# A change to a kernel

A Trainium2 kernel in raw Bass. Each change is traced through the code before it is run; then its result is given, and at the end why.

## The inputs

From the reference program:

~~~python
D_MODEL = 1024
BATCH = 1
SEQ = 512
DEPTH = 2
HEAD_DIM = 64
SWA_Q_HEADS = 8
SWA_KV_HEADS = 2
SWA_GROUP = SWA_Q_HEADS // SWA_KV_HEADS
SWA_WINDOW = 128
MOBA_HEADS = 8
MOBA_BLOCK = 256
MOBA_TOPK = 3
MOBA_Q_CHUNK = 128
HGRN_HEADS = 8
HGRN_DK = D_MODEL // HGRN_HEADS
HGRN_DV = D_MODEL // HGRN_HEADS
HGRN_WIDTH = HGRN_HEADS * HGRN_DK
HGRN_CHUNK = 64
D_FF = 2816
N_EVEN = (DEPTH + 1) // 2
N_ODD = DEPTH // 2
DEEPNORM_ALPHA = (2 * DEPTH) ** 0.25
DEEPNORM_BETA = (8 * DEPTH) ** -0.25
FFN_RES_WEIGHT = 0.5
LN_EPS = 1e-5
RMS_EPS = 1e-6
ATTN_SCALE = HEAD_DIM ** -0.5
SWA_Q_W = SWA_Q_HEADS * HEAD_DIM
SWA_KV_W = SWA_KV_HEADS * HEAD_DIM
MOBA_W = MOBA_HEADS * HEAD_DIM
EVEN_SPLITS = (SWA_Q_W, SWA_Q_W + SWA_KV_W, SWA_Q_W + 2 * SWA_KV_W,
               SWA_Q_W + 2 * SWA_KV_W + MOBA_W, SWA_Q_W + 2 * SWA_KV_W + 2 * MOBA_W)
EVEN_IN_WIDTH = SWA_Q_W + 2 * SWA_KV_W + 3 * MOBA_W
EVEN_OUT_WIDTH = SWA_Q_W + MOBA_W
_drawn_inputs = setup_inputs
def setup_inputs(seed: int = 0) -> dict:
    key = jax.random.key(seed)
    ks = jax.random.split(key, 13)
    f32 = jnp.float32
    def nrm(k, shape, scale):
        return jax.random.normal(k, shape, f32) * scale
    return {
        "x": nrm(ks[0], (BATCH, SEQ, D_MODEL), 1.0),
        "ffn_w1": nrm(ks[1], (DEPTH, 2, D_MODEL, D_FF), D_MODEL ** -0.5),
        "ffn_w3": nrm(ks[2], (DEPTH, 2, D_MODEL, D_FF), D_MODEL ** -0.5),
        "ffn_w2": nrm(ks[3], (DEPTH, 2, D_FF, D_MODEL), D_FF ** -0.5 * DEEPNORM_BETA),
        "ln_g": 1.0 + nrm(ks[4], (DEPTH, 3, D_MODEL), 0.02),
        "ln_b": nrm(ks[5], (DEPTH, 3, D_MODEL), 0.02),
        "attn_w_in": nrm(ks[6], (N_EVEN, D_MODEL, EVEN_IN_WIDTH), D_MODEL ** -0.5),
        "attn_sinks": nrm(ks[7], (N_EVEN, SWA_Q_HEADS), 1.0),
        "attn_w_out": nrm(ks[8], (N_EVEN, EVEN_OUT_WIDTH, D_MODEL), EVEN_OUT_WIDTH ** -0.5 * DEEPNORM_BETA),
        "hgrn_w_in": nrm(ks[9], (N_ODD, D_MODEL, 4 * HGRN_WIDTH), D_MODEL ** -0.5),
        "hgrn_norm_g": 1.0 + nrm(ks[10], (N_ODD, HGRN_DV), 0.02),
        "hgrn_w_out": nrm(ks[11], (N_ODD, HGRN_WIDTH, D_MODEL), HGRN_WIDTH ** -0.5 * DEEPNORM_BETA),
        "hgrn_lower_bounds": nrm(ks[12], (DEPTH, HGRN_WIDTH), 0.1),
    }
def setup_inputs(seed=0):
    import zlib
    import numpy as np
    out = dict(_drawn_inputs(seed))
    spreads = {}
    factors = {'attn_sinks': 8.0, 'hgrn_norm_g': 23.349, 'hgrn_lower_bounds': 8.0}
    for name, (base, spread) in spreads.items():
        noise = np.random.default_rng([zlib.crc32(name.encode()), seed]).standard_normal(out[name].shape)
        drawn = base * np.exp(spread * noise) if base else spread * noise
        out[name] = __import__('jax').numpy.asarray(drawn.astype(out[name].dtype))
    for name, factor in factors.items():
        out[name] = (out[name] * factor).astype(out[name].dtype)
    return out
~~~

## The kernel

This version passes the check below. Parts that the changes do not touch are left out, as marked.

~~~python
import numpy as np
import concourse.bass as bass
from concourse import mybir
from contextlib import ExitStack
F32 = mybir.dt.float32
F32R = mybir.dt.float32r
ALU = mybir.AluOpType
ACT = mybir.ActivationFunctionType
AX = mybir.AxisListType
P = 128
D = 1024
T = 512
DFF = 2816
NT = T // P
DC = D // P
GW = 256
NG = DFF // GW
SLAB = 2048
RING = 3
HALF = D // 2
# ... lines 21 to 27 left out
HALF_CHUNK = 64
FREE_AT_START = 4
HD = 64
# ... lines 31 to 36 left out
NP = 4
# ... lines 38 to 40 left out
PRODUCTS = ["P1", "P2", "P6", "P5", "P7", "P3", "P4"]
LEFT = {"P1": "A11", "P2": "A12", "P3": "S4", "P4": "A22", "P5": "S1", "P6": "S2", "P7": "S3"}
RIGHT = {"P1": "B11", "P2": "B21", "P3": "B22", "P4": "T4", "P5": "T1", "P6": "T2", "P7": "T3"}
LEFT_USER = {LEFT[name]: name for name in LEFT}
RIGHT_USER = {RIGHT[name]: name for name in RIGHT}
RIGHT_HALF = {RIGHT[name]: i % 2 for i, name in enumerate(PRODUCTS)}
# ... lines 47 to 80 left out
def mixer_schedule(kind):
# ... lines 82 to 84 left out
    steps = []
    if kind == "attn":
        steps += [("scores", 0)] + fill(1) + [("scores", 1)] + fill(1)
        for u in range(UNITS[4]):
            steps.append(("turn_probs", u))
            if u + 2 < UNITS[4]:
                steps.append(("scores", u + 2))
            steps += fill(FILLS[u][0])
            if u in TURN_OUT_AT:
                steps.append(("turn_out", TURN_OUT_AT[u]))
            steps += [("values", u)] + fill(FILLS[u][1])
        return steps + [("turn_out", 3)] + fill(2)
    for g in range(4):
        own = [("level", g, a) for a in range(0 if g == 0 else 2, 8)] + [("turn_keys", g), ("updates", g)]
        n = 4 * len(MIXER_SLABS[kind][1][g]) - 4
        for at, step in enumerate(own):
            steps += [step] + fill(n * (at + 1) // len(own) - n * at // len(own))
        steps.append(("outputs", g))
        if g < 3:
            steps.append(("level", g + 1, 0))
        steps += fill(1) + [("norm", g)] + fill(1)
        if g < 3:
            steps.append(("level", g + 1, 1))
        steps += fill(2) + [("turn_out", g)] if g < 3 else [("turn_out", g)] + fill(2)
    return steps
def splits(plan, urgent, reach):
    out = {}
    for at, step in enumerate(plan):
        if step[0] == "quarter" and step[2] == 3:
            near = [i for i in range(at + 1, min(at + 1 + reach, len(plan))) if plan[i][0] in urgent]
            out.setdefault(near[0] if near else at, []).append(step[1] + RING)
# ... lines 116 to 125 left out
def decay_at(m):
    return 2 * T - 4 * T // m
def build_trunk(nc, x_in, w1, w3, w2, ln_g, ln_b, aw_in, sinks, aw_out, hw_in, hnorm, hw_out, lbs_in, out,
# ... lines 129 to 133 left out
    slot_of, spare_slot, free = {}, {}, [0, 1, 2]
    for n, ph in enumerate(phases):
        s0 = bases[n][0]
        if ph[0] == "ffn":
            spare_slot[n] = free[2]
            for i in range(FFN_RING):
                slot_of[s0 + i] = free[i] if i < RING else free[1 - i % 2] if i < UPS else free[(i + 1 - UPS) % RING - 2]
        else:
            for i in range(SIZES[ph[0]][0]):
                slot_of[s0 + i] = free[i % RING]
            n_ = SIZES[ph[0]][0] % RING
            free = free[n_:] + free[:n_]
    before = [[p[0] for p in phases[:n] if p[0] != "ffn"] for n in range(len(phases))]
    block_base = [sum(mixer_blocks(kind) for kind in kinds) for kinds in before]
    out_base = [8 * len(kinds) for kinds in before]
    with ExitStack() as ctx:
        def sb(name, shape, dt=F32):
            return ctx.enter_context(nc.sbuf_tensor(name, shape, dt))
        def sem(name):
            return ctx.enter_context(nc.semaphore(name))
        raw = sb("raw", [P, RING, SLAB])
        w_hi = sb("w_hi", [P, RING, SLAB], F32R)
        w_lo = sb("w_lo", [P, RING, SLAB], F32R)
        x = sb("x", [P, NT, D])
        xt_hi = sb("xt_hi", [P, DC, T], F32R)
        xt_lo = sb("xt_lo", [P, DC, T], F32R)
# ... lines 160 to 167 left out
        gate = sb("gate", [P, 2, T])
        hid = sb("hid", [P, 2, T])
        h_hi = sb("h_hi", [P, 2, T], F32R)
        h_lo = sb("h_lo", [P, 2, T], F32R)
        psum = ctx.enter_context(nc.psum_tensor("psum", [P, 8 * T], F32))
        bank = [psum[:, i * T:(i + 1) * T] for i in range(8)]
        with ExitStack() as ffn_only:
# ... lines 175 to 178 left out
            hid_odd = over("hid_odd", [P, 2, T])
            left_sum1 = over("left_sum1", [P, 2, T // 2])
            a_hi = over("a_hi", [P, 5, 2, T // 2], F32R)
            a_lo = over("a_lo", [P, 5, 2, T // 2], F32R)
# ... lines 183 to 196 left out
        q_t = cut(2, 2, T)
        k_swa = cut(2, T)
        k_moba = cut(2, 2, T)
        v_swa = cut(NT, P)
        v_moba = cut(2, NT, GW)
        probs = cut(2, 8 * P)
        probs_t = cut(2, 8 * P)
        att_out_even = cut(NT, GW)
        dist_swa = cut(7 * P)
        dist_moba = [cut(3 * P), cut(3 * P), cut(4 * P)]
        att_out = [att_out_even, gate[:].rearrange("p j t -> p (j t)").rearrange("p (t n) -> p t n", n=GW)]
        cursor[0] = 0
        decay = cut(2, 2, T)
        qp = cut(2, 2, T)
        ks = cut(2, 2, T)
        values = cut(2, NT, GW)
        out_gate = cut(2, NT, GW)
        block_decay = cut(2 * T)
        squares = block_decay[:, 0:2 * T].rearrange("p (a b) -> p a b", b=P)
        within = cut(2, T)
        within_halves = within.rearrange("p h t -> p (h t)").rearrange("p (x i t) -> p x i t", i=2, t=HALF_CHUNK)
        keys_tok = cut(2, T)
        normed = keys_tok.rearrange("p h n -> p (h n)").rearrange("p (t n) -> p t n", n=GW)
        state = cut(2, 3, P)
        sig_pos, sig_neg = gate, hid
        def last_h(part, j):
            return part[:, 2 * j:2 * j + 2, T // 2:T]
        neg_max = sb("neg_max", [P, 3, 4])
        sums = sb("sums", [P, 4, 4])
# ... lines 226 to 248 left out
        ident_zeroed = sem("ident_zeroed")
        consts_ready = sem("consts_ready")
        raw_landed = [sem(f"raw_landed{i}") for i in range(RING)]
        hi_ready = sem("hi_ready")
        lo_ready = sem("lo_ready")
        up1_done = sem("up1_done")
        up3_done = sem("up3_done")
        gate_done = sem("gate_done")
        hid_done = sem("hid_done")
        h_hi_done = sem("h_hi_done")
        h_lo_done = sem("h_lo_done")
        y_done = sem("y_done")
        first_down_of_two = sem("first_down_of_two")
        even_landed = sem("even_landed")
        odd_landed = sem("odd_landed")
        left_summed = sem("left_summed")
        right_summed = sem("right_summed")
        left_hi_ready = sem("left_hi_ready")
        left_lo_ready = sem("left_lo_ready")
        right_hi_ready = sem("right_hi_ready")
# ... lines 269 to 274 stand in the diff
        stat_done = sem("stat_done")
        var_ready = sem("var_ready")
        rstd_ready = sem("rstd_ready")
        centred = sem("centred")
        scaled = sem("scaled")
        ln_done = sem("ln_done")
        turn_done = sem("turn_done")
        xt_hi_done = sem("xt_hi_done")
        xt_lo_done = sem("xt_lo_done")
        out_stored = sem("out_stored")
        small_loaded = sem("small_loaded")
        lb_turned = sem("lb_turned")
        lb_exp = sem("lb_exp")
        set_up = sem("set_up")
        masks_step = sem("masks_step")
        proj_done = sem("proj_done")
        proj_kept = sem("proj_kept")
        kv_halves = sem("kv_halves")
        kv_copied = [sem(f"kv_copied{i}") for i in range(2)]
        scores_done = sem("scores_done")
# ... lines 295 to 318 left out
        def product_count(f, p, name, t=1):
            return 14 * (NP * f + p) + 2 * PRODUCTS.index(name) + t + 1
        def added_count(f, p, name, i):
            return N_ADDED * (NP * f + p) + ADDED[name] + i
        def left_count(f, p, name):
            return 7 * (NP * f + p) + LEFT_ORDER.index(name) + 1
        def right_count(f, p, name):
            return 7 * (NP * f + p) + RIGHT_ORDER.index(name) + 1
        def left_sum_count(f, p, name):
            return 4 * (NP * f + p) + LEFT_SUMS.index(name) + 1
        def right_sum_count(f, p, name):
            return 4 * (NP * f + p) + RIGHT_SUMS.index(name) + 1
        raw_free, w_free, raw_loads = {}, {}, {}
        last_raw, last_w, n_loads = {}, {}, [0] * RING
        for n, ph in enumerate(phases):
# ... lines 334 to 336 left out
            for i, name in enumerate(names):
                s, slot = s0 + i, slot_of[s0 + i]
                if name is None and i == UPS:
                    last_raw[slot] = right_lo_ready, right_count(f, NP - 1, "T2")
                    last_w[slot] = product_done, product_count(f, NP - 1, "P4")
                raw_free[s], w_free[s] = last_raw.get(slot), last_w.get(slot)
                n_loads[slot] += 1
                raw_loads[s] = 16 * n_loads[slot]
                last_raw[slot] = lo_ready, s + 1
                if name is None and (i < UPS or i == UPS + 1):
                    g = min(i // 2, NG - 1)
                    last_w[slot] = (up3_done if i % 2 or i > UPS else up1_done, 2 * (NG * f + g) + 2)
                elif name is None and i == UPS + 2:
                    last_w[slot] = first_down_of_two, f + 1
                    downs += 1
                elif name is None or name[0] == "down":
                    last_w[slot] = y_done, 8 * (downs + 1)
                    downs += name is not None
                else:
                    blocks += 2
                    last_w[slot] = proj_done, blocks
        def left_parts(name):
            k = LEFT_SLOT[name]
            if k < 2:
                return [part[:].rearrange("p j t -> p (j t)")[:, k * T:(k + 1) * T].rearrange("p (j t) -> p j t", j=2)
                        for part in (h_hi, h_lo)]
            return a_hi[:, k - 2], a_lo[:, k - 2]
        def left_source(name):
            first, second = slice(0, T // 2), slice(T // 2, T)
            return {"A11": hid[:, :, first], "A21": hid[:, :, second], "A12": hid_odd[:, :, first],
                    "A22": hid_odd[:, :, second], "S1": left_sum1[:], "S2": hid[:, :, first],
                    "S3": hid[:, :, second], "S4": hid_odd[:, :, first]}[name]
        def right_parts(n, name):
            cols = slice(RIGHT_HALF[name] * SLAB // 2, (RIGHT_HALF[name] + 1) * SLAB // 2)
            return [part[:, spare_slot[n], cols].rearrange("p (c n) -> p c n", c=2) for part in (w_hi, w_lo)]
# ... lines 372 to 377 left out
        def right_free(f, p, name):
            at = PRODUCTS.index(RIGHT_USER[name])
            if at >= 2:
                return product_done, product_count(f, p, PRODUCTS[at - 2])
            if p:
                return product_done, product_count(f, p - 1, ("P4", "P3")[at])
            return up1_done, 2 * (NG * f + 1) + 2
        LAST_BANKS = bank[4:8] + bank[0:4]
# ... lines 386 to 389 left out
        def _(sp):
            def load_slab(s, src):
                if raw_free[s]:
                    sp.wait_ge(*raw_free[s])
                dst = raw[:, slot_of[s], :]
                sp.dma_start(dst.rearrange("p (c n) -> p c n", n=src.shape[-1]), src).then_inc(raw_landed[slot_of[s]], 16)
            def load_even(n, f, p, src):
                if p:
                    sp.wait_ge(right_lo_ready, right_count(f, p - 1, "T2"))
                else:
                    sp.wait_ge(lo_ready, bases[n][0] + 3)
                sp.dma_start(raw[:, spare_slot[n], :].rearrange("p (c n) -> p c n", n=D), src).then_inc(even_landed, 16)
            def load_odd(n, f, p, src):
                if p:
                    sp.wait_ge(right_lo_ready, right_count(f, p - 1, "T4"))
# ... lines 405 to 413 left out
            def up_slab(w, g):
                return w[:, g * GW:(g + 1) * GW].rearrange("(c p) n -> p c n", p=P)
            def down_slab(w, g):
                return w[g * GW:(g + 1) * GW, :].rearrange("(c p) n -> p c n", p=P)
            def load_x(t):
                sp.dma_start(x[:, t, :], x_in[0, t * P:(t + 1) * P, :]).then_inc(x_loaded[t], 16)
            def load_x_half(t, half, landed):
                cols = slice(half * HALF, (half + 1) * HALF)
                sp.dma_start(x[:, t, cols], x_in[0, t * P:(t + 1) * P, cols]).then_inc(landed, 16)
            def load_first_half(half, src, landed):
                dst = raw[:, 0, half * SLAB // 2:(half + 1) * SLAB // 2]
                sp.dma_start(dst.rearrange("p (c n) -> p c n", n=GW),
                             src[:, half * DC // 2:(half + 1) * DC // 2, :]).then_inc(landed, 16)
# ... lines 427 to 432 left out
            for n, (kind, wi, _, _) in enumerate(phases):
                s0 = bases[n][0]
                if kind == "ffn":
# ... lines 436 to 457 left out
                    for p in range(NP):
# ... lines 459 to 487 left out
            for half in range(2):
                cols = slice(half * HALF, (half + 1) * HALF)
                sp.wait_ge(ln_done, NT * last_phase + NT + half)
                sp.dma_start(out[0, (NT - 1) * P:T, cols], x[:, NT - 1, cols]).then_inc(out_stored, 16)
            sp.wait_ge(out_stored, 16 * (NT + 1))
        @block.gpsimd
        def _(pool):
# ... lines 495 to 499 left out
            steps = [0]
            def then(op):
                op.then_inc(masks_step, 1)
                steps[0] += 1
                pool.wait_ge(masks_step, steps[0])
# ... lines 505 to 514 left out
            def attention_tables():
                for table, tiles in [(dist_swa, SWA_UNITS[0] + SWA_UNITS[1])] + list(zip(dist_moba, MOBA_UNITS)):
                    at = 0
# ... lines 518 to 527 left out
            def low(s):
                pool.wait_ge(hi_ready, s + 1)
                for part in range(4):
                    cols = slice(part * SLAB // 4, (part + 1) * SLAB // 4)
                    op = pool.tensor_tensor(w_lo[:, slot_of[s], cols], raw[:, slot_of[s], cols],
                                            w_hi[:, slot_of[s], cols].bitcast(F32), ALU.subtract)
                op.then_inc(lo_ready, 1)
# ... lines 535 to 544 left out
            pool.wait_ge(lo_ready, 2)
# ... lines 546 to 586 left out
        def _(act):
            def high(s):
                act.wait_ge(raw_landed[slot_of[s]], raw_loads[s])
                if w_free[s]:
                    act.wait_ge(*w_free[s])
                act.activation(w_hi[:, slot_of[s], :], raw[:, slot_of[s], :], ACT.Copy).then_inc(hi_ready, 1)
# ... lines 593 to 598 left out
            def gates(G):
                for j in range(2):
                    act.wait_ge(up1_done, 2 * G + j + 1)
                    if G:
                        act.wait_ge(hid_done, 2 * (G - 1) + j + 1)
                    act.activation(gate[:, j, :], bank[j][:], ACT.Silu).then_inc(gate_done, 1)
            def left_high(f, p, name):
                if p:
                    act.wait_ge(product_done, product_count(f, p - 1, LEFT_USER[name]))
                if name[0] == "S":
                    act.wait_ge(left_summed, left_sum_count(f, p, name))
                else:
                    act.wait_ge(hid_done, 2 * (NG * f + 2 * p + (name != "A11")) + 2)
                act.activation(left_parts(name)[0], left_source(name), ACT.Copy).then_inc(left_hi_ready, 1)
            def right_high(n, f, p, name):
# ... lines 614 to 616 left out
                else:
                    act.wait_ge(even_landed if name[1] == "1" else odd_landed, 16 * (NP * f + p + 1))
                act.activation(right_parts(n, name)[0], right_source(n, name), ACT.Copy).then_inc(right_hi_ready, 1)
            def hid_high(src, G, used, count):
                for j in range(2):
                    act.wait_ge(hid_done, 2 * G + j + 1)
# ... lines 623 to 638 left out
            act.activation(w_hi[:, 0, 0:SLAB // 2], raw[:, 0, 0:SLAB // 2], ACT.Copy).then_inc(hi_half_ready, 1)
            first_turn_high(1)
            act.wait_ge(raw_landed[0], 16)
            act.activation(w_hi[:, 0, SLAB // 2:SLAB], raw[:, 0, SLAB // 2:SLAB], ACT.Copy).then_inc(hi_ready, 1)
# ... lines 643 to 683 left out
            def exponentials(u):
                pair, tiles, _, _ = attention_unit(u)
                act.wait_ge(neg_max_ready, u + 1)
                at = 0
# ... lines 688 to 702 left out
            def turned_out_high(outs, K, last):
                for j in range(2):
                    act.wait_ge(out_turned, outs + j + 1)
# ... lines 706 to 711 left out
            for n, (kind, _, _, _) in enumerate(phases):
                s0, K0, H0 = bases[n]
                if kind == "ffn":
# ... lines 715 to 754 left out
                    for j in range(2):
                        act.wait_ge(hid_done, 2 * (G0 + NG))
# ... lines 757 to 761 left out
                else:
                    slabs, plan = mixer_slabs(kind), mixer_schedule(kind)
                    block, outs = block_base[n], out_base[n]
# ... lines 765 to 802 left out
        def _(dve):
            def turn_low(turn, t):
                for b in range(2):
                    dve.wait_ge(xt_hi_done, 8 * turn + 2 * t + b + 1)
                    part = (slice(None), slice(4 * b, 4 * b + 4), slice(t * P, (t + 1) * P))
                    dve.tensor_tensor(xt_lo[part], bank[4 + 2 * (t % 2) + b].rearrange("p (c n) -> p c n", n=P),
                                      xt_hi[part].bitcast(F32), ALU.subtract).then_inc(xt_lo_done, 1)
            def hiddens(G):
                dst = (hid, hid_odd)[G % NG % 2]
                for j in range(2):
                    dve.wait_ge(gate_done, 2 * G + j + 1)
                    dve.wait_ge(up3_done, 2 * G + j + 1)
                    dve.tensor_tensor(dst[:, j, :], bank[2 + j][:], gate[:, j, :], ALU.mult).then_inc(hid_done, 1)
# ... lines 816 to 820 left out
            def left_sum(f, p, name):
                a, b, op, sum_of = {"S1": ("A21", "A22", ALU.add, None), "S3": ("A11", "A21", ALU.subtract, None),
                                    "S2": ("S1", "A11", ALU.subtract, "S1"), "S4": ("A12", "S2", ALU.subtract, "S2")}[name]
                dve.wait_ge(hid_done, 2 * (NG * f + 2 * p + 1) + 2)
# ... lines 825 to 827 left out
            def left_low(f, p, name):
                dve.wait_ge(left_hi_ready, left_count(f, p, name))
                hi, lo = left_parts(name)
                dve.tensor_tensor(lo, left_source(name), hi.bitcast(F32), ALU.subtract).then_inc(left_lo_ready, 1)
            def right_sum(n, f, p, name):
                a, b, op, sum_of = {"T3": ("B22", "B12", ALU.subtract, None), "T2": ("T3", "B11", ALU.add, "T3"),
                                    "T1": ("B12", "B11", ALU.subtract, None), "T4": ("B21", "T2", ALU.subtract, "T2")}[name]
                dve.wait_ge(even_landed, 16 * (NP * f + p + 1))
                dve.wait_ge(odd_landed, 16 * (NP * f + p + 1))
# ... lines 837 to 839 left out
            def right_low(n, f, p, name):
                dve.wait_ge(right_hi_ready, right_count(f, p, name))
                hi, lo = right_parts(n, name)
                dve.tensor_tensor(lo, right_source(n, name), hi.bitcast(F32), ALU.subtract).then_inc(right_lo_ready, 1)
# ... lines 844 to 846 left out
            def add_product(f, p, name, b0, targets, weight):
                for t in range(2):
                    dve.wait_ge(product_done, product_count(f, p, name, t))
                    for i, (row, half) in enumerate(targets):
                        if (row, t, half) in added_at:
                            dve.wait_ge(product_added, added_at[row, t, half])
                        added_at[row, t, half] = added_count(f, p, name, t * len(targets) + i + 1)
                        dve.scalar_tensor_tensor(out=x_piece(row, t, half), in0=bank[b0 + t][:], scalar=weight / ALPHA,
                                                 in1=x_piece(row, t, half), op0=ALU.mult,
                                                 op1=ALU.add).then_inc(product_added, 1)
            def keep_product(f, p, name, b0, kept, weight):
                for t in range(2):
                    dve.wait_ge(product_done, product_count(f, p, name, t))
                    if p == 0:
                        op = dve.tensor_scalar(kept[:, t, :], bank[b0 + t][:], weight / ALPHA, None, ALU.mult)
                    else:
                        dve.wait_ge(product_added, added_count(f, p - 1, name, t + 1))
                        op = dve.scalar_tensor_tensor(out=kept[:, t, :], in0=bank[b0 + t][:], scalar=weight / ALPHA,
                                                      in1=kept[:, t, :], op0=ALU.mult, op1=ALU.add)
                    op.then_inc(product_added, 1)
            combined = [0]
            def combine_kept(f):
# ... lines 869 to 871 left out
                dve.wait_ge(product_added, added_count(f, NP - 1, "P6", 2))
# ... lines 873 to 877 left out
                for row, half in ((0, 1), (1, 0), (1, 1)):
                    for t in range(2):
                        dve.wait_ge(product_added, added_at[row, t, half])
# ... lines 881 to 929 left out
            def keep_heads(u):
# ... lines 931 to 941 left out
                for i in range(2):
                    cols = slice((of_group + i) * HD, (of_group + i + 1) * HD)
# ... lines 944 to 954 left out
            def level(g, a):
                q_, k_, par = qp[:, g % 2], ks[:, g % 2], g % 2
                dve.wait_ge(level_done, 8 * g + a + 1)
                if a == 0:
                    for i in range(2):
                        rows = slice(i * HALF_CHUNK, (i + 1) * HALF_CHUNK)
# ... lines 961 to 983 left out
                else:
                    n_ = HALF_CHUNK // (2 * m)
                    for i in range(2):
                        rows = slice(i * HALF_CHUNK, (i + 1) * HALF_CHUNK)
# ... lines 988 to 1025 left out
            def last_down_and_norm(n, K, weight):
# ... lines 1027 to 1053 left out
                def normalise_halves(t):
                    dve.wait_ge(rstd_ready, NT * n + t + 1)
                    for half in range(2):
                        cols = slice(half * HALF, (half + 1) * HALF)
                        dve.scalar_tensor_tensor(out=x[:, t, cols], in0=x[:, t, cols], scalar=rstd[:, t:t + 1],
                                                 in1=lnb[:, cols], op0=ALU.mult, op1=ALU.add).then_inc(ln_done, 1)
# ... lines 1060 to 1092 left out
            def first_low(s):
                dve.wait_ge(hi_ready, s + 1)
                dve.tensor_tensor(w_lo[:, s, :], raw[:, s, :], w_hi[:, s, :].bitcast(F32),
                                  ALU.subtract).then_inc(lo_ready, 1)
            def first_turn_low(b):
                for t in range(2):
                    dve.wait_ge(xt_hi_done, 2 * b + t + 1)
                    part = (slice(None), slice(4 * b, 4 * b + 4), slice(t * P, (t + 1) * P))
                    dve.tensor_tensor(xt_lo[part], bank[4 + 2 * t + b].rearrange("p (c n) -> p c n", n=P),
                                      xt_hi[part].bitcast(F32), ALU.subtract).then_inc(xt_lo_done, 1)
            def first_low_half(half, ready, done):
                dve.wait_ge(ready, 1)
                cols = slice(half * SLAB // 2, (half + 1) * SLAB // 2)
                dve.tensor_tensor(w_lo[:, 0, cols], raw[:, 0, cols], w_hi[:, 0, cols].bitcast(F32),
                                  ALU.subtract).then_inc(done, 1)
# ... lines 1108 to 1110 left out
            first_low_half(1, hi_ready, lo_ready)
# ... lines 1112 to 1132 left out
            for n, (kind, _, _, weight) in enumerate(phases):
                s0, K0, H0 = bases[n]
                if kind == "ffn":
                    G0 = NG * ffn_index[n]
# ... lines 1137 to 1140 left out
                    for p in range(NP):
# ... lines 1142 to 1146 left out
                        if p:
                            add_product(fi, p - 1, "P4", 4, [(1, 0)], weight)
# ... lines 1149 to 1154 left out
                        keep_product(fi, p, "P1", 4, kept1, weight)
                        add_product(fi, p, "P2", 6, [(0, 0)], weight)
# ... lines 1157 to 1159 left out
                        if p < NP - 1:
# ... lines 1161 to 1163 left out
                        keep_product(fi, p, "P6", 4, kept6, weight)
                        right_low(n, fi, p, "T3")
                        add_product(fi, p, "P5", 6, [(0, 1), (1, 1)], weight)
                        right_low(n, fi, p, "B22")
                        if p == NP - 1:
                            combine_kept(fi)
                        add_product(fi, p, "P7", 4, [(1, 0), (1, 1)], weight)
                        add_product(fi, p, "P3", 6, [(0, 1)], weight)
                        right_low(n, fi, p, "T4")
                        if p < NP - 1:
                            right_low(n, fi, p + 1, "B21")
                    hiddens(G0 + NG - 2)
                    add_product(fi, NP - 1, "P4", 4, [(1, 0)], weight)
                    dve.wait_ge(product_added, N_ADDED * NP * (fi + 1))
# ... lines 1178 to 1180 left out
                    hiddens(G0 + NG - 1)
                    for j in range(2):
                        dve.wait_ge(h_hi_done, 2 * (H0 + 2) + j + 1)
                        dve.tensor_tensor(last_h(xt_lo, j), hid[:, j, :].rearrange("p (c n) -> p c n", c=2),
                                          last_h(xt_hi, j).bitcast(F32), ALU.subtract).then_inc(h_lo_done, 1)
                    last_down_and_norm(n, K0 + 1, weight)
                else:
                    slabs, plan = mixer_slabs(kind), mixer_schedule(kind)
                    banks = bank[0:2] if kind == "attn" else bank[6:8]
                    outs = out_base[n]
                    if kind == "attn":
                        dve.wait_ge(masks_step, MASK_STEPS + TABLE_STEPS)
                    if kind == "hgrn":
                        dve.memset(within_halves[HALF_CHUNK:P, :, 0, :], 0.0)
                        decays_and_keys(0, 0, block_base[n])
                        decays_and_keys(0, 1, block_base[n])
                    for step in plan:
# ... lines 1198 to 1218 left out
                        elif step[0] == "turn_out":
                            for j in range(2):
                                dve.wait_ge(h_hi_done, 2 * (H0 + step[1]) + j + 1)
                                src, high_, low_ = bank[4 + j], h_hi[:, j, :], h_lo[:, j, :]
                                if step[1] == 3:
                                    src, high_, low_ = (src.rearrange("p (c n) -> p c n", c=2), last_h(xt_hi, j),
                                                        last_h(xt_lo, j))
# ... lines 1226 to 1228 left out
        def _(pe):
            def three(out_, w, xs, first, last):
                pe.matmul(out_, w[0], xs[0], start=first, stop=False)
                pe.matmul(out_, w[0], xs[1], start=False, stop=False)
                return pe.matmul(out_, w[1], xs[0], start=False, stop=last)
            def features(out_, slot, j, tok, first_slab=False):
                for c in range(DC):
                    if first_slab and c == DC // 2:
                        pe.wait_ge(lo_ready, 1)
                        pe.wait_ge(xt_lo_done, 4)
                    cols = slice(c * GW + j * P, c * GW + (j + 1) * P)
                    mm = three(out_, (w_hi[:, slot, cols], w_lo[:, slot, cols]),
                               (xt_hi[:, c, tok], xt_lo[:, c, tok]), c == 0, c == DC - 1)
                return mm
            def turn(turn_no, t):
                if t >= 2:
                    pe.wait_ge(xt_lo_done, 8 * turn_no + 2 * (t - 1))
                if turn_no:
                    pe.wait_ge(ln_done, NT * (turn_no - 1) + t + 1)
                else:
                    pe.wait_ge(x_loaded[t], 16)
                for b in range(2):
                    for c in range(4):
                        mm = pe.transpose(bank[4 + 2 * (t % 2) + b][:, c * P:(c + 1) * P],
                                          x[:, t, (4 * b + c) * P:(4 * b + c + 1) * P], ident[:])
                    mm.then_inc(turn_done, 1)
            def up(s, G, done, freed, b0):
                pe.wait_ge(lo_ready, s + 1)
# ... lines 1257 to 1278 stand in the diff
            def begin(n, first_two):
                K = bases[n][1]
                if n == 0:
                    for b in range(2):
                        for t in range(2):
                            pe.wait_ge((x_half_loaded, x_loaded)[b][t], 16)
                            for c in range(4):
                                mm = pe.transpose(bank[4 + 2 * t + b][:, c * P:(c + 1) * P],
                                                  x[:, t, (4 * b + c) * P:(4 * b + c + 1) * P], ident[:])
                            mm.then_inc(turn_done, 1)
                        keep_clock((12, 8)[b])
                    pe.wait_ge(lo_half_ready, 1)
                    pe.wait_ge(xt_lo_done, 2)
                else:
                    if phases[n - 1][0] != "ffn":
                        turn(n, 0)
                        turn(n, 1)
                    pe.wait_ge(lo_ready, bases[n][0] + 1)
                    pe.wait_ge(y_added, FREE_AT_START + 8 * K - 2)
                    if phases[n - 1][0] != "ffn":
# ... lines 1299 to 1301 left out
                pe.wait_ge(lo_ready, bases[n][0] + 2)
# ... lines 1303 to 1317 left out
            def left_operand(c, t, last):
                if last:
                    in_half = slice(t % 2 * P, t % 2 * P + P)
                    return last_h(xt_hi, c)[:, t // 2, in_half], last_h(xt_lo, c)[:, t // 2, in_half]
                return h_hi[:, c, t * P:(t + 1) * P], h_lo[:, c, t * P:(t + 1) * P]
            def down_quarter(s, K, H, t, banks, last=False):
                slot = slot_of[s]
                if t == 0:
                    pe.wait_ge(lo_ready, s + 1)
                    pe.wait_ge(h_lo_done, 2 * H + 2)
                for k in (2 * t, 2 * t + 1):
# ... lines 1329 to 1331 left out
                    for c in range(2):
                        cols = slice(c * D + half * HALF, c * D + (half + 1) * HALF)
                        mm = three(banks[k % len(banks)][:], left_operand(c, t, last),
                                   (w_hi[:, slot, cols], w_lo[:, slot, cols]), c == 0, c == 1)
                    mm.then_inc(y_done, 1)
            def last_downs(n, s, K, H):
                def part(which, tiles):
                    slot = slot_of[s + which]
                    for t in tiles:
                        for half in range(2):
                            for c in range(2):
                                cols = slice(c * D + half * HALF, c * D + (half + 1) * HALF)
                                mm = three(LAST_BANKS[2 * t + half][:], left_operand(c, t, which == 1),
                                           (w_hi[:, slot, cols], w_lo[:, slot, cols]),
                                           which == 0 and c == 0, which == 1 and c == 1)
                            if which:
                                mm.then_inc(y_done, 1)
                    return mm
                pe.wait_ge(lo_ready, s + 1)
# ... lines 1351 to 1353 left out
                pe.wait_ge(lo_ready, s + 2)
# ... lines 1355 to 1363 left out
            def token_tiles(out_, slot, tiles, n_, first_col):
                for t in tiles:
                    at = t * n_ % T
                    tok = slice(t * P, (t + 1) * P)
                    for c in range(DC):
                        cols = slice(c * GW + first_col, c * GW + first_col + n_)
                        mm = three(out_[:, at:at + n_], (xt_hi[:, c, tok], xt_lo[:, c, tok]),
                                   (w_hi[:, slot, cols], w_lo[:, slot, cols]), c == 0, c == DC - 1)
                return mm
            def mixer_first_two(s0, slabs):
                def first_two(s, half, tiles):
                    for j in tiles:
                        out_ = bank[proj_bank(s, j)]
                        if slabs[s][0] == "kv" and j == 1:
                            mm = token_tiles(out_, slot_of[s0 + s], [2 * half, 2 * half + 1], P, P)
                        else:
                            tok = slice(half * T // 2, (half + 1) * T // 2)
                            mm = features(out_[:, tok], slot_of[s0 + s], j, tok)
                        if half:
                            mm.then_inc(proj_done, 1)
                return first_two
            def ffn_first_two(s0):
                def first_two(s, half, tiles):
                    tok = slice(half * T // 2, (half + 1) * T // 2)
                    for j in tiles:
                        mm = features(bank[2 * s + j][:, tok], slot_of[s0 + s], j, tok,
                                      s0 + s + half + j == 0)
                        if half:
                            mm.then_inc((up1_done, up3_done)[s], 1)
                return first_two
            def projected(s, name, quarter, block):
                slot = slot_of[s]
                j, half = divmod(quarter, 2)
                if quarter == 0:
                    pe.wait_ge(lo_ready, s + 1)
# ... lines 1399 to 1402 left out
                if not token_major:
                    for c in range(4 * half, 4 * half + 4):
                        cols = slice(c * GW + j * P, c * GW + (j + 1) * P)
                        mm = three(out_, (w_hi[:, slot, cols], w_lo[:, slot, cols]),
                                   (xt_hi[:, c, :], xt_lo[:, c, :]), c == 0, c == DC - 1)
                else:
                    mm = token_tiles(out_, slot, [2 * j + half], GW, 0)
                if half == 1:
                    mm.then_inc(proj_done, 1)
            def scores(u, blocks_needed):
# ... lines 1413 to 1420 left out
                at = 0
                for tile, keys in tiles:
                    for i in range(2):
                        rows = slice(i * HD, (i + 1) * HD)
                        kt = k_swa[rows, g, :] if pair < 4 else k_moba[rows, g % 2, pair % 2, :]
                        mm = pe.matmul(psum[:, (2 + i) * T + at:(2 + i) * T + at + len(keys) * P],
                                       q_t[rows, g % 2, pair % 2, tile * P:(tile + 1) * P],
                                       kt[:, keys[0] * P:(keys[-1] + 1) * P], start=True, stop=True)
                    at += len(keys) * P
                mm.then_inc(scores_done, 1)
            def turn_probs(u, H):
# ... lines 1432 to 1438 left out
                for b in range(blocks):
                    mm = pe.transpose(psum[:, 4 * T + b * P:4 * T + (b + 1) * P],
                                      probs[:, u % 2, b * P:(b + 1) * P], ident[:])
                mm.then_inc(probs_turned, 1)
            def weigh_values(u, blocks_needed):
# ... lines 1444 to 1450 left out
                for i in range(2):
                    head = 2 * pair + i
                    for tile, keys in tiles:
                        for key in keys:
                            v_ = v_swa[:, key, (head // 4) * HD:(head // 4 + 1) * HD] if head < 8 else \
                                v_moba[:, (head // 4) % 2, key, (head % 4) * HD:(head % 4 + 1) * HD]
                            mm = pe.matmul(bank[6 + i][:, tile * HD:(tile + 1) * HD],
# ... lines 1458 to 1460 left out
                if ends:
                    mm.then_inc(head_done, 1)
            def level_products(g, a, blocks_needed):
# ... lines 1464 to 1471 left out
                for x_ in range(8):
                    h, c = divmod(x_, 4)
                    for i in range(1 if m == HALF_CHUNK else 2):
                        keys = slice(c * P + i * HALF_CHUNK, c * P + (i + 1) * HALF_CHUNK)
                        if a == 0:
                            n_, rhs = HALF_CHUNK, qp[:, g % 2, h, keys]
                        elif m == HALF_CHUNK:
                            n_, rhs = HALF_CHUNK, qp[:, g % 2, h, c * P + m:(c + 1) * P]
                        else:
                            n_ = HALF_CHUNK // 2
                            rhs = qp[:, g % 2, h, keys].rearrange("p (b two e) -> p b two e", two=2, e=m)[:, :, 1, :]
                        out_ = bank[2 + a % 2][i * HALF_CHUNK:(i + 1) * HALF_CHUNK, x_ * n_:(x_ + 1) * n_]
                        mm = pe.matmul(out_, ks[:, g % 2, h, keys], rhs, start=True, stop=True)
                mm.then_inc(level_done, 1)
            def turn_keys(g, H):
# ... lines 1487 to 1489 left out
                for h in range(2):
                    for c in range(4):
                        mm = pe.transpose(bank[4 + h][:, c * P:(c + 1) * P], ks[:, g % 2, h, c * P:(c + 1) * P], ident[:])
                    mm.then_inc(keys_turned, 1)
            def updates(g, blocks_needed):
# ... lines 1495 to 1497 left out
                for h in range(2):
                    for c in range(3):
                        mm = pe.matmul(bank[2 + h][:, c * P:(c + 1) * P], keys_tok[:, h, c * P:(c + 1) * P],
                                       values[:, g % 2, c, h * P:(h + 1) * P], start=True, stop=True)
                mm.then_inc(updates_done, 1)
            def outputs(g):
                pe.wait_ge(states_ready, g + 1)
                for c in range(4):
                    for h in range(2):
                        out_ = bank[4 + c // 2][:, (c % 2) * GW + h * P:(c % 2) * GW + (h + 1) * P]
                        chunk = slice(c * P, (c + 1) * P)
                        mm = pe.matmul(out_, within[:, h, chunk], values[:, g % 2, c, h * P:(h + 1) * P],
                                       start=True, stop=c == 0)
                        if c:
                            mm = pe.matmul(out_, qp[:, g % 2, h, chunk], state[:, h, c - 1, :], start=False, stop=True)
                    if c % 2:
                        mm.then_inc(outputs_done, 1)
            def turn_out(src):
                for j in range(2):
                    for t in range(NT):
                        mm = pe.transpose(bank[4 + j][:, t * P:(t + 1) * P], src[:, t, j * P:(j + 1) * P], ident[:])
                    mm.then_inc(out_turned, 1)
            pe.wait_ge(consts_ready, 2)
            for n, (kind, _, _, _) in enumerate(phases):
                s0, K0, H0 = bases[n]
                if kind == "ffn":
                    G0 = NG * ffn_index[n]
                    begin(n, ffn_first_two(s0))
                    fi = ffn_index[n]
                    up(s0 + 2, G0 + 1, up1_done, gate_done, 0)
# ... lines 1528 to 1544 stand in the diff
                    down(s0 + UPS, K0, H0)
                    up(s0 + UPS + 1, G, up3_done, hid_done, 2)
                    last_downs(n, s0 + UPS + 2, K0 + 1, H0 + 2)
                else:
                    slabs, plan = mixer_slabs(kind), mixer_schedule(kind)
                    banks = bank[0:2] if kind == "attn" else bank[6:8]
                    first = block_base[n]
                    block = first + 4
                    turned = outs = 0
                    begin(n, mixer_first_two(s0, slabs))
                    for step in plan:
                        what, g = step[0], step[1]
                        if what == "quarter":
                            name, group = slabs[step[1]]
                            if name == "down":
                                if step[2] == 0 and kind == "attn":
                                    pe.wait_ge(proj_kept, block)
                                down_quarter(s0 + step[1], K0 + group, H0 + group, step[2], banks)
                            else:
                                if kind == "attn" and step[2] == 0:
                                    downs = sum(x[0] == "down" for x in slabs[:step[1]])
# ... lines 1566 to 1571 left out
                        elif what == "turn_probs":
                            turn_probs(step[1], H0 + outs)
# ... lines 1574 to 1587 left out
                        elif kind == "attn":
# ... lines 1589 to 1592 left out
                            outs += 1
# ... lines 1594 to 1596 left out
                    for t in range(NT):
                        down_quarter(s0 + len(slabs) - 1, K0 + 3, H0 + 3, t, LAST_BANKS, last=True)
_INS = ["x", "ffn_w1", "ffn_w3", "ffn_w2", "ln_g", "ln_b", "attn_w_in", "attn_sinks", "attn_w_out",
        "hgrn_w_in", "hgrn_norm_g", "hgrn_w_out", "hgrn_lower_bounds"]
def kernel(**inputs):
# ... lines 1602 to 1609 left out
    args.append(nc.dram_tensor("out_x", (1, T, D), F32, kind="ExternalOutput").ap())
    build_trunk(nc, *args)
    return run_bass_kernel_spmd(nc, [arrays], core_ids=[0]).results[0]["out_x"]
~~~

## The check

Each version is built for the chip and then run in the instruction-level simulator with its race detector on. The run must end, and the outputs must be finite and agree with the reference within bounds. A version can fail by a data race, a semaphore race, a deadlock, NaN or inf, wrong values, a read of memory that it has not written, or a refusal by the build. The simulator fills memory that was never written with NaN and refuses most reads of bytes that still belong to an earlier tile.

## Change 1, to the kernel above

~~~diff
--- before.py
+++ after.py
@@ -269,6 +269,9 @@
         right_lo_ready = sem("right_lo_ready")
         product_done = sem("product_done")
         product_added = sem("product_added")
+        up1_half_done = sem("up1_half_done")
+        up3_half_done = sem("up3_half_done")
+        product_half_done = sem("product_half_done")
         kept_combined = sem("kept_combined")
         y_added = sem("y_added")
         par_loaded = [sem(f"par_loaded{i}") for i in range(2)]
@@ -1257,22 +1260,47 @@
                 for j in range(2):
                     pe.wait_ge(freed, 2 * G - 1 + j)
                     features(bank[b0 + j], slot_of[s], j, slice(0, T)).then_inc(done, 1)
-            def product(n, f, p, name, b0):
+            def crossed(outs, operands, steps, second):
+                for c in range(steps):
+                    for a, b in ((0, 0), (0, 1), (1, 0)):
+                        for o in range(2):
+                            half = 1 - o if second else o
+                            rows = slice(half * HALF_CHUNK, (half + 1) * HALF_CHUNK)
+                            w, xs = operands(o, c)
+                            mm = pe.matmul(outs[o][:], w[a][rows], xs[b][rows],
+                                           start=not second and c == 0 and a + b == 0,
+                                           stop=second and c == steps - 1 and a == 1)
+                return mm
+            def up_half(second, s, f, G, done, half_done, freed, b0):
+                if second:
+                    pe.wait_ge(half_done, 2 * NP * f + G - NG * f - 1)
+                else:
+                    pe.wait_ge(lo_ready, s + 1)
+                    pe.wait_ge(freed, 2 * G)
+                slot = slot_of[s]
+                def operands(j, c):
+                    cols = slice(c * GW + j * P, c * GW + (j + 1) * P)
+                    return (w_hi[:, slot, cols], w_lo[:, slot, cols]), (xt_hi[:, c, :], xt_lo[:, c, :])
+                mm = crossed((bank[b0], bank[b0 + 1]), operands, DC, second)
+                mm.then_inc(*((done, 2) if second else (half_done, 1)))
+            def product_half(second, n, f, p, name, b0):
                 a_hi_, a_lo_ = left_parts(LEFT[name])
                 b_hi_, b_lo_ = right_parts(n, RIGHT[name])
-                pe.wait_ge(left_lo_ready, left_count(f, p, LEFT[name]))
-                pe.wait_ge(right_lo_ready, right_count(f, p, RIGHT[name]))
                 at = PRODUCTS.index(name)
-                q, last_user = (p, PRODUCTS[at - 2]) if at >= 2 else (p - 1, ("P4", "P3")[at])
-                for t in range(2):
-                    tok = slice(t * P, (t + 1) * P)
+                if second:
+                    pe.wait_ge(product_half_done, 7 * (NP * f + p) + at + 1)
+                else:
+                    pe.wait_ge(left_lo_ready, left_count(f, p, LEFT[name]))
+                    pe.wait_ge(right_lo_ready, right_count(f, p, RIGHT[name]))
+                    q, last_user = (p, PRODUCTS[at - 2]) if at >= 2 else (p - 1, ("P4", "P3")[at])
                     if q >= 0:
                         n_targets = (2, 1)[last_user not in ("P5", "P7")]
-                        pe.wait_ge(product_added, added_count(f, q, last_user, n_targets * (t + 1)))
-                    for c in range(2):
-                        mm = three(bank[b0 + t][:], (a_hi_[:, c, tok], a_lo_[:, c, tok]),
-                                   (b_hi_[:, c, :], b_lo_[:, c, :]), c == 0, c == 1)
-                    mm.then_inc(product_done, 1)
+                        pe.wait_ge(product_added, added_count(f, q, last_user, 2 * n_targets))
+                def operands(t, c):
+                    tok = slice(t * P, (t + 1) * P)
+                    return (a_hi_[:, c, tok], a_lo_[:, c, tok]), (b_hi_[:, c, :], b_lo_[:, c, :])
+                mm = crossed((bank[b0], bank[b0 + 1]), operands, 2, second)
+                mm.then_inc(*((product_done, 2) if second else (product_half_done, 1)))
             def keep_clock(times):
                 for _ in range(times):
                     pe.transpose(bank[1][:, 0:P], ident[:], ident[:])
@@ -1528,17 +1556,21 @@
                     up(s0 + 3, G0 + 1, up3_done, hid_done, 2)
                     for p in range(NP):
                         G = G0 + 2 * p + 2
-                        up(s0 + 4 * p + 4, G, up1_done, gate_done, 0)
-                        product(n, fi, p, "P1", 4)
-                        product(n, fi, p, "P2", 6)
-                        up(s0 + 4 * p + 5, G, up3_done, hid_done, 2)
-                        product(n, fi, p, "P6", 4)
-                        product(n, fi, p, "P5", 6)
-                        up(s0 + 4 * p + 6, G + 1, up1_done, gate_done, 0)
-                        product(n, fi, p, "P7", 4)
-                        product(n, fi, p, "P3", 6)
-                        up(s0 + 4 * p + 7, G + 1, up3_done, hid_done, 2)
-                        product(n, fi, p, "P4", 4)
+                        for second in (False, True):
+                            up_half(second, s0 + 4 * p + 4, fi, G, up1_done, up1_half_done, gate_done, 0)
+                            product_half(second, n, fi, p, "P1", 4)
+                            product_half(second, n, fi, p, "P2", 6)
+                        for second in (False, True):
+                            up_half(second, s0 + 4 * p + 5, fi, G, up3_done, up3_half_done, hid_done, 2)
+                            product_half(second, n, fi, p, "P6", 4)
+                            product_half(second, n, fi, p, "P5", 6)
+                        for second in (False, True):
+                            up_half(second, s0 + 4 * p + 6, fi, G + 1, up1_done, up1_half_done, gate_done, 0)
+                            product_half(second, n, fi, p, "P7", 4)
+                            product_half(second, n, fi, p, "P3", 6)
+                        for second in (False, True):
+                            up_half(second, s0 + 4 * p + 7, fi, G + 1, up3_done, up3_half_done, hid_done, 2)
+                            product_half(second, n, fi, p, "P4", 4)
                     G = G0 + NG - 1
                     up(s0 + UPS - 1, G, up1_done, gate_done, 0)
                     pe.wait_ge(product_added, N_ADDED * NP * (fi + 1))
~~~

### Trace

**Step 1. The hunks.**
- Hunk 1 adds three semaphores: `up1_half_done`, `up3_half_done`, `product_half_done`.
- Hunk 2 replaces `product` by `crossed`, `up_half` and `product_half`. It touches banks 0-1 (up1), 2-3 (up3), 4-5 and 6-7 (products). Every contraction of 128 rows becomes two of 64. `up1_done`, `up3_done` and `product_done` rise by 2 at once.
- Hunk 3 reorders the PE loop over `p` into four sections, each running all first halves and then all second halves.

**Step 2. Is the sum complete?** In the first pass `half = o`, so `outs[0]` receives rows 0:64 and `outs[1]` rows 64:128. In the second pass `half = 1 - o`, so `outs[0]` receives rows 64:128 and `outs[1]` rows 0:64. Each pass runs `(0,0),(0,1),(1,0)` for every `c`, the same three terms as `three`. Each bank gets both row halves of hi·hi, hi·lo and lo·hi, which is the old sum in another order.

**Step 3. Do the written bits survive the gap?** `start` holds only for `not second and c == 0 and a + b == 0`, once for each `o`, hence once per bank. The Trainium skill's PSUM page says that a first matmul clears the bits of its whole bank and no other. In section one the banks between the passes are 0,1 then 4,5 then 6,7, and no other start reaches any of them before its second pass. In section two they are 2,3, 4,5 and 6,7; in section four 2,3 and 4,5. The second pass adds with `start=False`, so the partial sums hold.

**Step 4. Do two row tiles collide in one bank?** The same page warns that TensorE writes from different row tiles into one bank raise a collision, and that software must order them. Within a pass, bank `b0` sees only one row tile and bank `b0+1` only the other. The danger is the change of pass. For `up_half` the second pass waits on `half_done` at `2 * NP * f + G - NG * f - 1`. At f=0, p=0 that is 1 for G=2 and 2 for G=3. At p=2, G=6 it is 5, and G+1 gives 6. At p=3 it is 7 and 8. At f=1, p=0, G=13 gives 8+13-11-1 = 9. Eight increments per FFN agree with this. For products, `7 * (NP * f + p) + at + 1` with seven increments per `p` runs 1..7, 8..14, and so on, in the order of PRODUCTS, which is the loop's order.

The increment sits on the last matmul of the pass, and the TensorE page states that matmuls complete in program order, so earlier writes to the other bank are covered. Full 128-row writes to the same banks lie behind `gate_done`, `hid_done` or `product_added`, which follow completed reads.

**Step 5. Are banks free when a first pass writes?** up1 at G waits `gate_done >= 2*G`, so both gates of G-1 are read out. The old wait was `2*G-1+j`, whose larger value is equal. up3 waits `hid_done >= 2*G`, likewise. Products wait for `2 * n_targets` additions of the last user: P6 waits for P1's two, and P3 for P5's four. At p=0, P1 and P2 skip that wait as before. Their left operands still need `left_lo_ready`, behind `hid_done` of group 0 or 1 and so behind earlier Vector work in that FFN. The new first pass of P1 still follows `up(s0 + 3, ...)`. No reader is overtaken on the printed lines.

**Step 6. Does a jump of 2 upset a waiter?** `gates` waits `2*G+j+1`, `add_product` waits `product_count(..., t)`, and the slab release waits `2*(NG*f+g)+2`. All are at-least waits, and one engine raises each semaphore. For t=0 the odd count is now met at the even value, when both tiles are finished, so the wait is only later. The plain `up` calls before and after the loop still add 1 twice, so totals agree: G=10 begins at 20.

**Step 7. Are operands legal and names present?** `w[a][rows]` gives a 64-row stationary of 128 columns, and the moving operand is 64 rows by 512 columns; both start at 0 or 64. `scores` already issues matmuls on rows 0:64 and 64:128. The output of 512 fp32 is one bank. The F32R operands are unchanged in type. `w_hi`, `xt_hi`, `a_hi` and the right parts are written in full before `lo_ready`, `xt_lo_done`, `left_lo_ready` and `right_lo_ready`; the first passes keep these waits, except `xt_lo_done`, which PE waits for earlier.

**Step 8. Are operands overwritten before the second pass?** Left and right slots are released by `product_done`, and slabs by `up1_done` or `up3_done`; all now rise on the second pass. No early release arises.

**Step 9. Can the new order deadlock?** Each section's first passes now precede completion of that section's up. The question is whether a first pass needs something behind that completion.

Section one: P1 needs B11, released by P4 of p-1, and P2 needs B21, released by P3 of p-1; left A12 needs `hid_done` of group 2p+1, whose up3 ended in the previous trip.
Section two: T2 needs P1 done and T1 needs P2 done, both second passes of section one.
Section three: T3 needs P6 and B22 needs P5.
Section four: T4 needs P7, and bank 4 needs P7's additions.
No direct cycle appears.

An indirect one could come from queue order. If Vector ran `hiddens` of group 2p+2 (waiting on this section's `up3_done`) before `right_low` of T1, P5's first pass would wait for ever. The same holds on ScalarE if `gates` of 2p+3 stood before `right_high` of B22, or `high` of the next up3 slab before T1.

Printed Vector lines show T3, B22 and T4 placed by the product that frees them. Lines 1157-1163, which hold T2, T1 and probably `hiddens`, are left out, as are ScalarE's 715-754. No cycle can be shown from what is printed. An order by readiness under the old PE sequence puts T1, freed by P2, ahead of the later up3, which is compatible.

**Step 10. What of hid itself?** Vector's `left_low` reads `hid` before the next even `hiddens` in its own order, untouched here. The later up3 only delays that write.

**Step 11. Weighing.** Arithmetic, bits, bank ownership and counts agree. The riskiest new access is the second pass writing a bank with the other row tile; `pe.wait_ge(half_done, ...)` and `pe.wait_ge(product_half_done, ...)` close it. The remaining risk is a deadlock through unseen queue order on Vector or ScalarE. The forecast is a pass.

Verdict before the run: it passes the check (chance of passing: 70 in 100).

### Result

The version passed the check. It also gave the right result on a Trainium2 chip.

## Why change 1 passed

A near version failed with a data race:

~~~text
PsumBankConflict: PSUM bank conflict (core 0): PE WRITE(psum) and the earlier PE WRITE(psum) both use PSUM bank 0, partitions 0-31, and nothing orders them: the earlier instruction is PE instruction #292 and engine PE is only synchronized with PE instructions through #197. PSUM collision: two Tensor Engine matmuls from different row tiles (stationary operands at SBUF partitions 0 and 64, tiling mode 64x128) write the same PSUM bank quadrant (partitions 0-127 and 0-127) without ordering. The PE array runs different row tiles of one tiling mode concurrently; on trn2 this is NRT error 1004 (PSUM_COLLISION) at 4 or more fp32 columns per matmul and silently wrong sums at 1-2 columns.
[cut]
~~~

From that version to this one:

~~~diff
--- before.py
+++ after.py
@@ -270,4 +270,7 @@
         product_done = sem("product_done")
         product_added = sem("product_added")
+        up1_half_done = sem("up1_half_done")
+        up3_half_done = sem("up3_half_done")
+        product_half_done = sem("product_half_done")
         kept_combined = sem("kept_combined")
         y_added = sem("y_added")
@@ -1253,42 +1256,50 @@
                                           x[:, t, (4 * b + c) * P:(4 * b + c + 1) * P], ident[:])
                     mm.then_inc(turn_done, 1)
-            def crossed(outs, operands, steps):
-                last = [None, None]
-                for phase in range(2):
-                    for c in range(steps):
-                        for a, b in ((0, 0), (0, 1), (1, 0)):
-                            for o in range(2):
-                                half = o if phase == 0 else 1 - o
-                                rows = slice(half * HALF_CHUNK, (half + 1) * HALF_CHUNK)
-                                w, xs = operands(o, c)
-                                last[o] = pe.matmul(outs[o][:], w[a][rows], xs[b][rows],
-                                                    start=phase == 0 and c == 0 and a + b == 0,
-                                                    stop=phase == 1 and c == steps - 1 and a == 1)
-                return last
             def up(s, G, done, freed, b0):
                 pe.wait_ge(lo_ready, s + 1)
                 for j in range(2):
                     pe.wait_ge(freed, 2 * G - 1 + j)
+                    features(bank[b0 + j], slot_of[s], j, slice(0, T)).then_inc(done, 1)
+            def crossed(outs, operands, steps, second):
+                for c in range(steps):
+                    for a, b in ((0, 0), (0, 1), (1, 0)):
+                        for o in range(2):
+                            half = 1 - o if second else o
+                            rows = slice(half * HALF_CHUNK, (half + 1) * HALF_CHUNK)
+                            w, xs = operands(o, c)
+                            mm = pe.matmul(outs[o][:], w[a][rows], xs[b][rows],
+                                           start=not second and c == 0 and a + b == 0,
+                                           stop=second and c == steps - 1 and a == 1)
+                return mm
+            def up_half(second, s, f, G, done, half_done, freed, b0):
+                if second:
+                    pe.wait_ge(half_done, 2 * NP * f + G - NG * f - 1)
+                else:
+                    pe.wait_ge(lo_ready, s + 1)
+                    pe.wait_ge(freed, 2 * G)
                 slot = slot_of[s]
                 def operands(j, c):
                     cols = slice(c * GW + j * P, c * GW + (j + 1) * P)
                     return (w_hi[:, slot, cols], w_lo[:, slot, cols]), (xt_hi[:, c, :], xt_lo[:, c, :])
-                for mm in crossed((bank[b0], bank[b0 + 1]), operands, DC):
-                    mm.then_inc(done, 1)
-            def product(n, f, p, name, b0):
+                mm = crossed((bank[b0], bank[b0 + 1]), operands, DC, second)
+                mm.then_inc(*((done, 2) if second else (half_done, 1)))
+            def product_half(second, n, f, p, name, b0):
                 a_hi_, a_lo_ = left_parts(LEFT[name])
                 b_hi_, b_lo_ = right_parts(n, RIGHT[name])
-                pe.wait_ge(left_lo_ready, left_count(f, p, LEFT[name]))
-                pe.wait_ge(right_lo_ready, right_count(f, p, RIGHT[name]))
                 at = PRODUCTS.index(name)
-                q, last_user = (p, PRODUCTS[at - 2]) if at >= 2 else (p - 1, ("P4", "P3")[at])
-                if q >= 0:
-                    n_targets = (2, 1)[last_user not in ("P5", "P7")]
-                    pe.wait_ge(product_added, added_count(f, q, last_user, 2 * n_targets))
+                if second:
+                    pe.wait_ge(product_half_done, 7 * (NP * f + p) + at + 1)
+                else:
+                    pe.wait_ge(left_lo_ready, left_count(f, p, LEFT[name]))
+                    pe.wait_ge(right_lo_ready, right_count(f, p, RIGHT[name]))
+                    q, last_user = (p, PRODUCTS[at - 2]) if at >= 2 else (p - 1, ("P4", "P3")[at])
+                    if q >= 0:
+                        n_targets = (2, 1)[last_user not in ("P5", "P7")]
+                        pe.wait_ge(product_added, added_count(f, q, last_user, 2 * n_targets))
                 def operands(t, c):
                     tok = slice(t * P, (t + 1) * P)
                     return (a_hi_[:, c, tok], a_lo_[:, c, tok]), (b_hi_[:, c, :], b_lo_[:, c, :])
-                for mm in crossed((bank[b0], bank[b0 + 1]), operands, 2):
-                    mm.then_inc(product_done, 1)
+                mm = crossed((bank[b0], bank[b0 + 1]), operands, 2, second)
+                mm.then_inc(*((product_done, 2) if second else (product_half_done, 1)))
             def keep_clock(times):
                 for _ in range(times):
@@ -1546,15 +1557,19 @@
                     for p in range(NP):
                         G = G0 + 2 * p + 2
-                        up(s0 + 4 * p + 4, G, up1_done, gate_done, 0)
-                        product(n, fi, p, "P1", 4)
-                        product(n, fi, p, "P2", 6)
-                        up(s0 + 4 * p + 5, G, up3_done, hid_done, 2)
-                        product(n, fi, p, "P6", 4)
-                        product(n, fi, p, "P5", 6)
-                        up(s0 + 4 * p + 6, G + 1, up1_done, gate_done, 0)
-                        product(n, fi, p, "P7", 4)
-                        product(n, fi, p, "P3", 6)
-                        up(s0 + 4 * p + 7, G + 1, up3_done, hid_done, 2)
-                        product(n, fi, p, "P4", 4)
+                        for second in (False, True):
+                            up_half(second, s0 + 4 * p + 4, fi, G, up1_done, up1_half_done, gate_done, 0)
+                            product_half(second, n, fi, p, "P1", 4)
+                            product_half(second, n, fi, p, "P2", 6)
+                        for second in (False, True):
+                            up_half(second, s0 + 4 * p + 5, fi, G, up3_done, up3_half_done, hid_done, 2)
+                            product_half(second, n, fi, p, "P6", 4)
+                            product_half(second, n, fi, p, "P5", 6)
+                        for second in (False, True):
+                            up_half(second, s0 + 4 * p + 6, fi, G + 1, up1_done, up1_half_done, gate_done, 0)
+                            product_half(second, n, fi, p, "P7", 4)
+                            product_half(second, n, fi, p, "P3", 6)
+                        for second in (False, True):
+                            up_half(second, s0 + 4 * p + 7, fi, G + 1, up3_done, up3_half_done, hid_done, 2)
+                            product_half(second, n, fi, p, "P4", 4)
                     G = G0 + NG - 1
                     up(s0 + UPS - 1, G, up1_done, gate_done, 0)
~~~

The place most likely to break is the change of pass. In `crossed`, the second pass sets `half = 1 - o`, so `outs[0]`, written from rows 0:64, is written again from rows 64:128, a different row tile. The skill's PSUM page leaves ordering two such writes into one bank to software. Here `pe.wait_ge(half_done, 2 * NP * f + G - NG * f - 1)` and `pe.wait_ge(product_half_done, 7 * (NP * f + p) + at + 1)` do it. The awaited increment rides on the last matmul of the first pass, and the TensorE page says matmuls complete in program order.

The near version ran `for phase in range(2)` inside one `crossed` with no wait between phases. Its message names bank 0, two PE writes, stationary operands at partitions 0 and 64, and PE synchronized only through #197 while the earlier write is #292. The message does not print the line, but of the lines that differ only an up1 `crossed` writes `bank[0]` from 64-row tiles, and `pe.wait_ge(freed, ...)` separates one `up` from the next on those banks, so the pair is the two phases of one `crossed`. The four `up` calls outside the loop ran `crossed` there too; here they are back on `features`, with all 128 rows.

Inside a pass the two tiles go to `bank[b0]` and `bank[b0 + 1]`, so they do not meet. The sum survives the gap because `start` is true once per bank, and the loop puts no other start on that bank between its passes.

The trace in hindsight. The forecast was right, and step 4 decided it: its counts 1, 2, 5, 6, 7, 8, 9 and 1..7, 8..14 recount correctly.

Step 8, "all now rise on the second pass": groups 0, 1 and 10 of each FFN still raise `up1_done` and `up3_done` by plain increments of 1, with no second pass. Step 9, "whose up3 ended in the previous trip": at p=0 group 1's up3 is `up(s0 + 3, ...)`, before the loop. Step 9, "placed by the product that frees them": P7 frees T4, but `right_low` for T4 is printed after P3's addition. Step 1, "Every contraction of 128 rows becomes two of 64", and its rise by 2 hold only inside the loop over `p`; the four plain `up` calls keep 128 rows. Step 9 counts lines 1157-1163 as left out, but `if p < NP - 1:` among them is printed. None changes the finding.

Step 9's order for T1 and `hiddens`, and step 10's order on Vector, rested on left-out lines. The pass settles step 9's deadlock doubt in the simulator; the chip run gave the right result too.

To carry over. When a TensorE contraction is split into row tiles of one tiling mode that accumulate into one PSUM bank, check that a wait on the earlier tile's completed matmul, or an explicit drain, stands before the other tile's first write to that bank; PE program order alone was refused here.
